# A change to a kernel

A Trainium2 kernel in Tile. Each change is traced through the code before it is run; then its result is given, and at the end why.

## The inputs

From the reference program:

~~~python
D_MODEL = 1024
BATCH = 1
SEQ = 256
DEPTH = 4
N_MIXERS = 3
N_GDN = (DEPTH + 2) // 3
N_SB = (DEPTH + 1) // 3
N_DSA = DEPTH // 3
D_FF = 2816
NORM_EPS = 1e-6
ROPE_THETA = 500000.0
Q_BLOCK = 128
GDN_HEADS = 8
GDN_HEAD_DIM = 128
GDN_DIM = GDN_HEADS * GDN_HEAD_DIM
GDN_CONV = 4
GDN_CHUNK = 64
GDN_IN = 4 * GDN_DIM + 2 * GDN_HEADS
SB_HEADS = 8
SB_HEAD_DIM = 128
SB_DIM = SB_HEADS * SB_HEAD_DIM
DSA_HEADS = 8
DSA_Q_RANK = 384
DSA_KV_RANK = 256
DSA_ROPE_DIM = 32
DSA_NOPE_DIM = 96
DSA_QK_DIM = DSA_ROPE_DIM + DSA_NOPE_DIM
DSA_V_DIM = 128
DSA_IDX_HEADS = 8
DSA_IDX_DIM = 64
DSA_TOPK_MAX = 256
DSA_IN = DSA_Q_RANK + DSA_KV_RANK + DSA_ROPE_DIM + DSA_IDX_DIM + DSA_IDX_HEADS
DEPTH_2 = 2
GRID_W = 64
CTX_LEN = 256
N_SUB = 3
NA_HEADS = 8
NA_HEAD_DIM = 64
NA_KH = 8
NA_KW = 16
ML_HEADS = 4
ML_HEAD_DIM = 128
ML_CHUNK = 128
ROPE_THETA_2 = 10000.0
SG_CHUNK = 128
SG_WIDTH = 2048
SG_GROUPS = 8
NA_WIDTH = NA_HEADS * NA_HEAD_DIM
ML_WIDTH = ML_HEADS * ML_HEAD_DIM
def setup_inputs(seed=0):
    out = dict(first_inputs(seed))
    for name, value in second_inputs(seed + 1).items():
        if name != "x":
            out[name + "_2"] = value
    return out
def setup_inputs(seed=0):
    import zlib
    import numpy as np
    out = dict(_drawn_inputs(seed))
    spreads = {}
    factors = {'dsa_cq_norm': 3.309,
     'dsa_ckv_norm': 8.0,
     'dsa_kidx_norm': 3.391,
     'na_rpb_2': 47.613,
     'ml_head_g_2': 8.0,
     'sg_ln_g_2': 8.0,
     'sg_ln_b_2': 40.959,
     'sg_b_s_2': 3.888}
    for name, (base, spread) in spreads.items():
        noise = np.random.default_rng([zlib.crc32(name.encode()), seed]).standard_normal(out[name].shape)
        drawn = base * np.exp(spread * noise) if base else spread * noise
        out[name] = jnp.asarray(drawn.astype(out[name].dtype))
    for name, factor in factors.items():
        out[name] = (out[name] * factor).astype(out[name].dtype)
    return out
~~~

## The kernel

This version passes the check below. Parts that the changes do not touch are left out, as marked.

~~~python
import math
from contextlib import ExitStack, contextmanager
import numpy as np
import concourse.bacc as bacc
import concourse.bass as bass
import concourse.tile as tile
from concourse import bass_utils, mybir
F32 = mybir.dt.float32
F32R = mybir.dt.float32r
AF = mybir.ActivationFunctionType
ALU = mybir.AluOpType
AX = mybir.AxisListType
PSUM = bass.MemoryType.PSUM
D = 1024
# ... lines 15 to 20 stand in the diff
    for cols in groups:
        width = sum(w for _, w in cols)
        nk = min(2 * (1024 // width), rows // 128)
        out.append([(k0, min(nk, rows // 128 - k0), cols)
                    for k0 in range(0, rows // 128, nk)])
    return out
def weave(main, other, every):
    n = 0
    for _ in main:
        n += 1
        if n % every == 0:
            next(other, None)
    for _ in other:
        pass
# ... lines 35 to 39 left out
def window_bias(rpb):
    rows, width, kw = 4, 64, 16
    cols = np.arange(width)
    first = np.clip(cols - kw // 2, 0, width - kw)
    out = np.full((8, rows, width, rows, width), NEG, rpb.dtype)
    for i in range(rows):
        for a in range(rows):
            for q in range(width):
# ... lines 48 to 50 left out
class Weights:
    def __init__(self, net, name, array, groups):
        rows = array.shape[0]
# ... lines 54 to 58 left out
        for g in self.groups:
            self.first.append(i)
            for k0, nk, cols in g:
                width = sum(w for _, w in cols)
                at = 0
                view = packed[i, :, :nk * width].reshape(128, nk, width)
                for c0, w in cols:
                    view[:, :, at:at + w] = array[k0 * 128:(k0 + nk) * 128, c0:c0 + w].reshape(
                        nk, 128, w).transpose(1, 0, 2)
                    at += w
                i += 1
        self.ap = net.input(name, packed)
class Net:
    def __init__(self, nc, inputs):
# ... lines 73 to 82 stand in the diff
        return self.nc.dram_tensor(name, array.shape, mybir.dt.from_np(array.dtype),
                                   kind="ExternalInput").ap()
    def start(self, tc, ctx):
        self.tc = tc
        nc = self.nc
        pool = lambda name, bufs, **k: ctx.enter_context(tc.tile_pool(name=name, bufs=bufs, **k))
        self.cp = pool("consts", 1)
        self.rawp = pool("raw", 3)
        self.hip = pool("whi", 4)
        self.lop = pool("wlo", 4)
        self.p4 = pool("slot4", 17)
        self.p2 = pool("slot2", 10)
        self.p1 = pool("slot1", 15)
        self.sp = pool("small", 30)
        self.gp = pool("gates", 2)
# ... lines 98 to 104 stand in the diff
        blk = np.arange(32)
        tables = {
            "ident": part == free,
            "ones": np.ones((128, 128)),
            "le": part <= free,
            "lt": part < free,
            "gt": part > free,
            "ge": part >= free,
            "ident32": part % 32 == blk[None, :],
        }
        tables["after"] = (part < free) * NEG
        tables["before"] = (part > free) * NEG
        for b in (1, 2, 4, 8, 16):
            r, c = part % 32 // b, blk[None, :] // b
            tables[f"level{b}"] = (c % 2 == 1) & (r == c - 1)
        width = sum(v.shape[1] for v in tables.values())
        src = self.input("c_tables", np.concatenate([v.astype(np.float32) for v in tables.values()], 1))
        self.tables = self.cp.tile([128, width], F32, name="tables")
        nc.sync.dma_start(self.tables, src)
        at = 0
        for k, v in tables.items():
            setattr(self, k, self.tables[:, at:at + v.shape[1]])
            at += v.shape[1]
        self.mhalf = self.cp.tile([128, 1], F32, name="mhalf")
        nc.vector.memset(self.mhalf, -0.5)
    def t4(self, shape, name="a", dtype=F32):
        return self.p4.tile(shape, dtype, name=self.uid(name), tag="s4")
    def t2(self, shape, name="b", dtype=F32):
        return self.p2.tile(shape, dtype, name=self.uid(name), tag="s2")
    def t1(self, shape, name="c", dtype=F32):
        return self.p1.tile(shape, dtype, name=self.uid(name), tag="s1")
    def ts(self, n, name="s"):
        return self.sp.tile([128, n], F32, name=self.uid(name), tag="sm")
    def bank(self, shape=(128, 512), name="p"):
        return self.ps.tile(list(shape), F32, name=self.uid(name), tag="ps")
    def uid(self, s):
        self.n += 1
        return f"{s}_{self.n}"
    def wload(self, w, g, u0=0, u1=None):
        nc = self.nc
        out = []
        for j, (k0, nk, cols) in list(enumerate(w.groups[g]))[u0:u1]:
            width = sum(c for _, c in cols)
            n = nk * width
            raw = self.rawp.tile([128, 2048], F32, name=self.uid("raw"), tag="raw")
            nc.sync.dma_start(raw[:, :n], w.ap[w.first[g] + j][:, :n])
            step = -(-nk // 2)
            for a in range(0, nk, step):
                kn = min(step, nk - a)
                hi = self.hip.tile([128, kn, width], F32R, name=self.uid("wh"), tag="wh")
                lo = self.lop.tile([128, kn, width], F32R, name=self.uid("wl"), tag="wl")
                part = raw[:, a * width:(a + kn) * width].rearrange("p (k c) -> p k c", k=kn)
                nc.scalar.activation(hi, part, AF.Copy)
                nc.vector.tensor_sub(lo, part, hi)
                out.append((k0 + a, kn, hi, lo))
        return out
    def mm3(self, out, xh, xl, wh, wl, start, stop):
        t = self.nc.tensor
        t.matmul(out, xh, wh, start=start, stop=False)
        t.matmul(out, xh, wl, start=False, stop=False)
        t.matmul(out, xl, wh, start=False, stop=stop)
    def mmk(self, outs, xts, units, c0, c1, first=True, last=True, by_tile=False):
        if by_tile:
            for out, xt in zip(outs, xts):
                self.mmk([out], [xt], units, c0, c1, first, last)
            return
        for j, (k0, nk, hi, lo) in enumerate(units):
            for k in range(nk):
                for out, (xh, xl) in zip(outs, xts):
                    self.mm3(out, xh[:, k0 + k], xl[:, k0 + k], hi[:, k, c0:c1], lo[:, k, c0:c1],
                             first and j == 0 and k == 0,
                             last and j == len(units) - 1 and k == nk - 1)
    def rstd(self, x, n, eps=EPS):
        nc = self.nc
        ss, r = self.ts(1), self.ts(1)
        junk = self.t4([128, x.shape[-1]], "junk")
# ... lines 181 to 187 left out
    def split(self, hi, lo, src):
        self.nc.scalar.activation(hi, src, AF.Copy)
        self.nc.vector.tensor_sub(lo, src, hi)
    def transposed(self, x, nk, gain=None, shift=None, name="xt", into=None):
        nc = self.nc
        hi, lo = into or self.parts(nk, name)
        for k0 in range(0, nk, 4):
            kn = min(4, nk - k0)
            pt = self.bank((128, 4, 128), "pt")
            for k in range(kn):
                nc.tensor.transpose(pt[:, k], x[:, (k0 + k) * 128:(k0 + k + 1) * 128], self.ident)
            if gain is None:
                self.split(hi[:, k0:k0 + kn], lo[:, k0:k0 + kn], pt[:, :kn])
                continue
            if shift is not None:
                full = self.t2([128, 4, 128], "xg")
            for k in range(kn):
                g = gain[:, k0 + k:k0 + k + 1]
                if shift is None:
                    nc.scalar.activation(hi[:, k0 + k], pt[:, k], AF.Copy, scale=g)
                    nc.vector.scalar_tensor_tensor(lo[:, k0 + k], pt[:, k], g, hi[:, k0 + k],
                                                   op0=ALU.mult, op1=ALU.subtract)
                else:
                    b = shift[:, k0 + k:k0 + k + 1]
                    nc.scalar.activation(hi[:, k0 + k], pt[:, k], AF.Identity, scale=g, bias=b)
                    nc.vector.tensor_scalar(full[:, k], pt[:, k], g, b, op0=ALU.mult, op1=ALU.add)
                    nc.vector.tensor_sub(lo[:, k0 + k], full[:, k], hi[:, k0 + k])
        return hi, lo
    def ffn(self, x, xts, rs, wgu, wdn, residual):
        nc = self.nc
        nch = 6
# ... lines 219 to 227 stand in the diff
            else:
                ug = uu = self.wload(wgu, 10)
                width, g0, u0 = 256, 0, 256
            sgs = []
            pgs = [self.bank() for _ in range(NT)]
            self.mmk(pgs, xts, ug, 0, 512, by_tile=c == 0)
            for t in range(NT):
                sg = self.t2([128, width], "sg")
                nc.scalar.activation(sg, pgs[t][:, :width], AF.Silu, scale=1.0 if rs is None else rs[t])
                sgs.append(sg)
            pus = [p[:, width:] for p in pgs]
            if c < 5:
                pus = [self.bank() for _ in range(NT)]
                self.mmk(pus, xts, uu, 0, 512)
            for t in range(NT):
                pu, sg = pus[t], sgs[t]
                h = self.t2([128, width], "h")
                if rs is None:
# ... lines 246 to 248 left out
                hts[c, t] = self.transposed(h, width // 128, name="ht")
        def down(c, n, units, tiles=range(NT)):
            for j, (_, kn, hi, lo) in enumerate(units):
                for k in range(kn):
                    for t in tiles:
                        hh, hl = hts[c, t]
                        kt = kn * j + k
                        s = slice(512 * n, 512 * n + 512) if c == 5 else slice(0, 512)
                        self.mm3(acc[t][n], hh[:, kt], hl[:, kt], hi[:, k, s], lo[:, k, s],
                                 c == 0 and kt == 0, c == 5 and kt == 1)
        chunk(0)
        for c in range(1, nch):
            chunk(c)
            for n in range(2 if c < 5 else 1):
                down(c - 1, n, self.wload(wdn, 2 * (c - 1) + n))
        u4, u5 = self.wload(wdn, 9), self.wload(wdn, 10)
        out = []
        for t in range(NT):
# ... lines 267 to 269 left out
            out.append(residual(x[t], acc[t], t))
        return out
    def accs(self):
        return [[self.acc.tile([128, 512], F32, name=self.uid("acc"), tag="acc") for _ in range(2)]
                for _ in range(NT)]
    def half(self, x, acc, t):
        xn = self.t4([128, D], "x")
        for n in range(2):
            s = slice(n * 512, n * 512 + 512)
            self.nc.vector.scalar_tensor_tensor(xn[:, s], acc[n], 0.5, x[:, s],
                                                op0=ALU.mult, op1=ALU.add)
        return xn
    def ffn_weights(self, name, gu, down):
        groups = []
        for c in range(5):
            groups += [[(512 * c, 512)], [(FF + 512 * c, 512)]]
        groups.append([(2560, 256), (FF + 2560, 256)])
        wgu = Weights(self, name + "_gu", gu, groups)
        wdn = DownWeights(self, name + "_dn", down)
        return wgu, wdn
    def cols(self, name, rows):
        a = np.concatenate([r.reshape(-1, 128) for r in rows], 0).T
        ap = self.input(name, a)
        t = self.cp.tile([128, a.shape[1]], F32, name=name)
        self.nc.sync.dma_start(t, ap)
        return t
    def rms_ffn(self, x, gain, wgu, wdn):
        xts = [self.transposed(x[t], 8, gain) for t in range(NT)]
        rs = [self.rstd(x[t], D) for t in range(NT)]
        return self.ffn(x, xts, rs, wgu, wdn, self.half)
    def load_x(self, name, a):
        ap = self.input(name, a)
        out = []
        for t in range(NT):
            xt = self.t4([128, D], "x")
            self.nc.sync.dma_start(xt, ap[t * 128:(t + 1) * 128])
            out.append(xt)
        return out
    def normed(self, x, gain):
        xts = [self.transposed(x[t], 8, gain) for t in range(NT)]
        rs = [self.rstd(x[t], D) for t in range(NT)]
        self.fresh = True
        return rs, xts
    def project(self, w, g, xts, use, tiles=range(NT)):
        units = self.wload(w, g)
        width = sum(c for _, c in w.groups[g][0][2])
        ps = [self.acc.tile([128, width], F32, name=self.uid("pj"), tag="acc") for _ in tiles]
        self.mmk(ps, [xts[t] for t in tiles], units, 0, width, by_tile=self.fresh)
        self.fresh = False
        for t, p in zip(tiles, ps):
            use(t, p)
    def project_out(self, w, xts, x, residual):
        acc = self.accs()
        for n in range(2):
            last = len(w.groups[n])
            for u in range(0, last, 2):
                units = [(k0 % 8, *more) for k0, *more in self.wload(w, n, u, u + 2)]
                parts = [xt[u // 2] if isinstance(xt, list) else xt for xt in xts]
                self.mmk([a[n] for a in acc], parts, units, 0, 512, u == 0, u + 2 == last,
                         by_tile=n == 1 and u + 2 == last)
        return [residual(x[t], acc[t], t) for t in range(NT)]
    def full(self, x, acc, t):
        xn = self.t4([128, D], "x")
        for n in range(2):
            s = slice(n * 512, n * 512 + 512)
            self.nc.vector.tensor_add(xn[:, s], acc[n], x[:, s])
        return xn
    def halves(self, name, array):
        return Weights(self, name, array, [[(c, 512)] for c in range(0, array.shape[1], 512)])
    @contextmanager
    def table_of_log_and_exp(self, after):
        if self.log_exp is None and after is not None:
            with self.tc.issue_after(after.ins):
                self.log_exp = self.nc.scalar.preload_act_table_set("natural_log_exp_and_others")
        with self.tc.issue_after(self.log_exp.ins):
            yield
    def stick_breaking(self, x, gain, w_in, w_out):
        nc = self.nc
        rs, xts = self.normed(x, gain)
        qt, kt, v = [None] * 2, [None] * 2, [None] * NT
        for t in range(NT):
            v[t] = self.t4([128, 8, 128], "v")
        def heads(g, scale):
            dst = self.t4([128, 4, 256], "qk")
            def use(t, p):
                nat = self.t2([128, 512], "nat")
                nc.scalar.activation(nat, p, AF.Copy, scale=rs[t])
# ... lines 357 to 362 left out
        ots = [self.parts(8, "ot") for _ in range(NT)]
# ... lines 364 to 368 left out
        def breaks(g, h):
            z = self.bank((128, 384), "z")
            nc.tensor.matmul(z[:, :256], kt[g][:, h, :128], qt[g][:, h, :], start=True, stop=True)
            nc.tensor.matmul(z[:, 256:], kt[g][:, h, 128:], qt[g][:, h, 128:], start=True, stop=True)
# ... lines 373 to 391 left out
        def attend(g, h):
# ... lines 393 to 396 left out
            for t in range(NT):
                hi, lo = ots[t]
                self.split(hi[:, hs], lo[:, hs], o[:, t * 128:(t + 1) * 128])
        def values(g):
            def use(t, p):
                nc.scalar.activation(v[t][:, 4 * g:4 * g + 4].rearrange("p a b -> p (a b)"), p,
                                     AF.Copy, scale=rs[t])
            self.project(w_in, 4 + g, xts, use)
# ... lines 405 to 410 stand in the diff
            for h in range(4):
                attend(g, h)
        return self.project_out(w_out, ots, x, self.full)
    def gdn(self, x, gain, j):
        nc, inp = self.nc, self.inputs
        H = 8
        w_in = Weights(self, f"gdn_in{j}", inp["gdn_w_in"][j],
                       [[(c, 512)] for c in range(0, 4096, 512)] + [[(4096, 16)]])
        w_out = self.halves(f"gdn_out{j}", inp["gdn_w_out"][j])
        conv = self.small_input(f"gdn_conv{j}",
                                inp["gdn_conv"][j].reshape(4, 24, 128).transpose(2, 1, 0))
        rows = self.small_input(f"gdn_rows{j}", np.broadcast_to(np.concatenate(
            [inp["gdn_a_log"][j], inp["gdn_dt_bias"][j], inp["gdn_norm"][j]]), (128, 144)))
        a_log, dt_bias, norm = rows[:, :8], rows[:, 8:16], rows[:, 16:]
        rs, xts = self.normed(x, gain)
# ... lines 426 to 454 left out
        for t in range(NT):
            ht = slice(t * 8, t * 8 + 8)
            gm = self.t4([128, H, 128], "gm")
            nc.vector.tensor_mul(gm, self.le[:, None, :].to_broadcast([128, H, 128]), wide(g[:, ht]))
# ... lines 459 to 465 left out
            dec.append(d)
            dec_b.append(db)
        kq = [[self.t4([128, 4, 2, 128], "kq") for _ in range(2)] for _ in range(NT)]
        def conv_group(g6, table, g2=None, which=0):
            nat = [self.t2([128, 512], "nat") for _ in range(NT)]
            def use(t, p):
                nc.scalar.activation(nat[t], p, AF.Copy, scale=rs[t])
            self.project(w_in, g6, xts, use)
            ys = []
            for pr in range(2):
# ... lines 476 to 481 left out
                for c in range(2):
                    taps = conv[:, 4 * g6 + 2 * pr + c, :]
                    nc.scalar.activation(y[:, c], pt[:, c], AF.Copy, scale=taps[:, 3:4])
# ... lines 485 to 487 left out
                with self.tc.issue_after(table.ins):
                    if g2 is None:
                        nc.scalar.activation(y, y, AF.Silu)
                    else:
                        for t in range(NT):
                            nc.scalar.activation(kq[t][g2][:, 2 * pr:2 * pr + 2, which, :],
                                                 y[:, :, t * 128:(t + 1) * 128], AF.Silu)
                ys.append(y)
# ... lines 496 to 519 left out
        def products(g2):
            g4 = slice(4 * g2, 4 * g2 + 4)
# ... lines 522 to 529 left out
            for pr in range(2):
                for t in range(NT):
# ... lines 532 to 535 left out
                    hs = slice(4 * g2 + 2 * pr, 4 * g2 + 2 * pr + 2)
                    nc.vector.tensor_mul(lt_[t][:, hs], pk[:, :, 0], lt_[t][:, hs])
                    nc.vector.tensor_mul(qm[t][:, hs], pk[:, :, 1], qm[t][:, hs])
            nc.vector.tensor_mul(ed[:, g4], ed[:, g4], nk[:, 0])
            pt = self.bank((128, 4, 128), "pt")
            for c in range(4):
                nc.tensor.transpose(pt[:, c], kq[0][g2][:, c, 0, :], self.ident)
            nc.vector.tensor_mul(kd[:, g4], pt, ed[:, g4, None].to_broadcast([128, 4, 128]))
        for g2 in range(2):
            conv_group(2 + g2, e_last, g2, 0)
# ... lines 546 to 551 stand in the diff
        def rest():
            for g2 in range(2):
                ys = conv_group(4 + g2, e_last)
                yield
                for t in range(NT):
                    pt = self.bank((128, 4, 128), "pt")
                    for c in range(4):
                        nc.tensor.transpose(pt[:, c], ys[c // 2][:, c % 2, t * 128:(t + 1) * 128], self.ident)
                    nc.vector.tensor_mul(vn[t][:, 4 * g2:4 * g2 + 4], pt, inv_nk[
                        :, 8 * t + 4 * g2:8 * t + 4 * g2 + 4, None].to_broadcast([128, 4, 128]))
                yield
            for g2 in range(2):
                def use(t, p):
                    zt = zs[t][:, 4 * g2:4 * g2 + 4]
                    with self.tc.issue_after(e_last.ins):
                        nc.scalar.activation(flat(zt), p, AF.Silu, scale=rs[t])
                    nc.vector.tensor_mul(zt, zt, norm[:, None, :].to_broadcast([128, 4, 128]))
# ... lines 569 to 574 stand in the diff
        os_ = vn
# ... lines 576 to 581 stand in the diff
                    ks = self.bank((128, 4, 128), "ks")
                    for h in range(4 * n, 4 * n + 4):
                        nc.tensor.matmul(ks[:, h % 4], key(h, t, 0), state[:, h], start=True, stop=True)
                    rhs = self.t2([128, 4, 128], "r")
                    nc.vector.tensor_mul(rhs, ks, wide4(ec[:, hs]))
                    nc.vector.tensor_sub(rhs, vn[t][:, hs], rhs)
                pu = self.bank((128, 4, 128), "pu")
# ... lines 589 to 604 left out
                if t == 0:
                    nc.scalar.activation(os_[t][:, hs], po, AF.Copy)
# ... lines 607 to 609 left out
        for t in range(NT):
# ... lines 611 to 615 left out
            yts.append(self.transposed(flat(o), 8, name="yt"))
        return self.project_out(w_out, yts, x, self.full)
    def head_rstd(self, o, nh, eps=EPS):
        nc = self.nc
        d = o.shape[-1]
# ... lines 621 to 627 left out
    def inverses(self, lts):
        nc = self.nc
        H = 8
        quads = [slice(32 * c, 32 * c + 32) for c in range(4)]
# ... lines 632 to 642 left out
        for lt in lts:
# ... lines 644 to 646 left out
            diag.append(ld)
            us.append(None)
        for level in (1, 2, 4, 8, 16):
            mask = getattr(self, f"level{level}")
            for t, ld in enumerate(diag):
# ... lines 652 to 655 left out
                else:
                    px, py = self.bank((128, H, 32), "px"), self.bank((128, H, 32), "py")
                    tiles(px, pt, flipped(us[t]))
                    xs = small("xs")
                    nc.scalar.activation(xs, px, AF.Copy)
                    tiles(py, xs, us[t])
                    nc.vector.tensor_sub(new, us[t], py)
                us[t] = new
                yield
        for lt, u32 in zip(lts, us):
            t32 = flipped(u32)
            px, py = self.bank((128, H, 32), "px"), self.bank((128, H, 64), "py")
            xs = small("xs")
# ... lines 669 to 675 left out
            for a, b in pairs:
                nc.scalar.activation(xs[b], px[b], AF.Copy)
            for h in range(H):
                for a, b in pairs:
                    nc.tensor.matmul(py[b, h, :32], u32[b, h], xs[b, h], start=True, stop=True)
                    nc.tensor.matmul(py[a, h, 32:], xs[b, h], u32[b, h], start=True, stop=True)
            for c, q in enumerate(quads):
                at = slice(32 * (c % 2), 32 * (c % 2) + 32)
# ... lines 684 to 689 left out
            yield
            lo, hi = slice(0, 64), slice(64, 128)
            px, py = self.bank((128, H, 64), "px"), self.bank((128, H, 64), "py")
            xs = self.t2([128, H, 64], "xs")
            u = lt
            for h in range(H):
                nc.tensor.matmul(px[hi, h], lt[lo, h, hi], t64[lo, h], start=True, stop=True)
            nc.scalar.activation(xs[hi], px[hi], AF.Copy)
            for h in range(H):
                nc.tensor.matmul(py[lo, h], xs[hi, h], u64[hi, h], start=True, stop=True)
            nc.gpsimd.memset(u[hi, :, lo], 0.0)
            nc.vector.tensor_copy(u[lo, :, lo], u64[lo])
            nc.vector.tensor_copy(u[hi, :, hi], u64[hi])
            nc.vector.tensor_scalar(u[lo, :, hi], py[lo], -1.0, None, op0=ALU.mult)
# ... lines 704 to 711 left out
    def dsa(self, x, gain):
        nc, inp = self.nc, self.inputs
        H, TOPK = 8, 64
# ... lines 715 to 729 left out
        rs, xts = self.normed(x, gain)
# ... lines 731 to 766 left out
        def queries(t, p):
            nc.scalar.activation(cq[t], p, AF.Copy, scale=rs[t])
# ... lines 769 to 774 left out
        def index(t, p):
            qi = self.t2([128, H, 64], "qi")
            nc.scalar.activation(qi.rearrange("p a b -> p (a b)"), p, AF.Copy, scale=rq[t])
# ... lines 778 to 784 left out
        def select(t):
# ... lines 786 to 788 left out
            for h in range(H):
                half = slice(64 * (h % 2), 64 * (h % 2) + 64)
# ... lines 791 to 799 left out
                if h % 4 == 3:
                    yield
# ... lines 802 to 804 left out
            src, dst = score, other
            for _ in range(TOPK // 8):
                m8 = self.ts(8)
                nc.vector.max(m8, src)
                nc.vector.match_replace(dst, m8, src, -3e38)
                src, dst = dst, src
            yield
            pen = keep[:, 0:128] if t == 0 else keep[:, 128:384]
            nc.vector.tensor_scalar(pen, src, -2e38, NEG, op0=ALU.is_gt, op1=ALU.mult)
# ... lines 814 to 820 left out
        qt = [self.t4([128, 4, 256], "qt") for _ in range(2)]
        kt = [self.t4([128, 4, 256], "kt") for _ in range(2)]
        v = [self.t4([128, H, 128], "v") for _ in range(NT)]
        def flip(nat, dst, t, s):
# ... lines 825 to 827 left out
            nc.scalar.activation(dst[:, :, t * 128:(t + 1) * 128], pt, AF.Copy, scale=s)
        def head_queries(g):
            def use(t, p):
                nat, src = self.t2([128, 4, 128], "qn"), self.t1([128, 4, 32], "qs")
                p = p.rearrange("p (a b) -> p a b", a=4)
                nc.scalar.activation(nat, p, AF.Copy, scale=rq[t])
                nc.vector.tensor_copy(src, nat[:, :, :32])
                rotate(nat, src, t, 16, 0)
                flip(nat, qt[g], t, scale)
            self.project(w_uq, g, cqts, use)
        def head_keys(g):
            def use(t, p):
                nat = self.t2([128, 4, 128], "kn")
                nc.scalar.activation(nat[:, :, 32:], p.rearrange("p (a b) -> p a b", a=4), AF.Copy, scale=rkv[t])
                nc.vector.tensor_copy(nat[:, :, :32], krope[:, t, None, :].to_broadcast([128, 4, 32]))
                flip(nat, kt[g], t, 1.0)
            self.project(w_uk, g, ckts, use)
        def head_values(g):
            def use(t, p):
                nc.scalar.activation(v[t][:, 4 * g:4 * g + 4].rearrange("p a b -> p (a b)"), p,
                                     AF.Copy, scale=rkv[t])
            self.project(w_uv, g, ckts, use)
        ots = [self.parts(8, "ot") for _ in range(NT)]
        probs = {}
        def scores(h):
            g, hh = divmod(h, 4)
            z = self.bank((128, 384), "z")
            nc.tensor.matmul(z[:, :128], qt[g][:, hh, :128], kt[g][:, hh, :128], start=True, stop=True)
            nc.tensor.matmul(z[:, 128:], qt[g][:, hh, 128:], kt[g][:, hh, :], start=True, stop=True)
# ... lines 857 to 859 left out
            for t in range(NT):
                c = slice(0, 128) if t == 0 else slice(128, 384)
# ... lines 862 to 864 left out
            for t in range(NT):
                c = slice(0, 128) if t == 0 else slice(128, 384)
                nc.vector.tensor_scalar(s[:, c], s[:, c], d[:, t:t + 1], None, op0=ALU.mult)
        def flips(h):
# ... lines 869 to 873 left out
            nc.scalar.activation(probs[h], pt, AF.Copy)
        def attend(h):
# ... lines 876 to 879 left out
            for t in range(NT):
                hi, lo = ots[t]
                self.split(hi[:, h], lo[:, h], o[:, t * 128:(t + 1) * 128])
        def selections():
            for t in range(NT):
                yield from select(t)
        def heads():
            for make in (head_queries, head_keys, head_values):
                for g in range(2):
# ... lines 889 to 905 stand in the diff
                x = self.stick_breaking(x, gain, self.halves("sb_in", inp["sb_w_in"][j]),
# ... lines 907 to 912 stand in the diff
    def cols_input(self, name, array):
        ap = self.input(name, array)
        t = self.cp.tile(list(array.shape), F32, name=name)
        self.nc.sync.dma_start(t, ap)
# ... lines 917 to 926 stand in the diff
                [inp["b_mod_2"][l].reshape(72, 128).T, inp["norm_g_2"][l].reshape(24, 128).T], 1))
            terms = {0: 9, 1: 0 if l else 5}
            for m in terms:
                if terms[m]:
                    self.mods[l, m] = self.cp.tile([128, 72], F32, name=f"mod{l}{m}")
            sums = {}
            def finish(m, j, n):
                out = self.mods[l, m][:, 24 * j:24 * j + 8 * n]
                p = self.bank((128, 24))[:, :8 * n]
                for q in range(4):
                    nc.tensor.matmul(p[32 * q:32 * q + 32], self.ident32,
                                     sums[m].rearrange("p (c q) -> p q c", q=4)[:, q, :8 * n],
                                     start=True, stop=True)
                nc.vector.tensor_add(out, p, b[:, 24 * j:24 * j + 8 * n])
                s = out[:, 8:16]
                nc.vector.scalar_tensor_tensor(s, s, 1.0, b[:, 72 + 8 * j:80 + 8 * j],
                                               op0=ALU.add, op1=ALU.mult)
            for term in range(9):
                who = [m for m in terms if term < terms[m]]
                if term % 3 == 0:
                    for m in who:
                        sums[m] = self.mp.tile([128, 96], F32, name=self.uid("msum"), tag="ms", bufs=3)
                for n in range(2):
                    accs = [self.mp.tile([128, 512], F32, name=self.uid("ma"), tag="ma") for _ in who]
                    for u, (k0, nk, _) in enumerate(w.groups[2 * term + n]):
                        for a in range(0, nk, 2):
                            raw = self.gp.tile([128, 2, 512], F32, name=self.uid("mr"), tag="gate")
                            nc.sync.dma_start(raw, w.ap[w.first[2 * term + n] + u][
                                :, a * 512:a * 512 + 1024].rearrange("p (k c) -> p k c", k=2))
                            for m, acc in zip(who, accs):
                                for k in range(2):
                                    c = cond[:, 8 * m + k0 + a + k:8 * m + k0 + a + k + 1]
                                    if k0 + a + k == 0:
                                        nc.vector.tensor_scalar(acc, raw[:, k], c, None, op0=ALU.mult)
# ... lines 961 to 976 stand in the diff
        out = self.gp.tile([128, D], F32, name=self.uid("gate"), tag="gate")
        for n in range(2):
            d = self.t2([128, 4, 128], "dg")
            nc.vector.tensor_mul(d, self.ident[:, None, :].to_broadcast([128, 4, 128]),
                                 col[:, 4 * n:4 * n + 4, None].to_broadcast([128, 4, 128]))
            p = self.bank()
# ... lines 983 to 996 stand in the diff
        def residual(x, acc, t):
            xn = self.t4([128, D], "x")
            for n in range(2):
                s = slice(n * 512, n * 512 + 512)
                self.nc.vector.tensor_mul(xn[:, s], acc[n], gate[:, s])
                self.nc.vector.tensor_add(xn[:, s], xn[:, s], x[:, s])
            return xn
        return residual
# ... lines 1005 to 1018 stand in the diff
        x = self.even_mixer(x, ctx, mw)
        x = self.modulated_ffn(x, 0, 0, 2, fw[0, 1])
        x = self.modulated_ffn(x, 1, 0, 0, fw[1, 0])
        x = self.spatial_gating(x)
        x = self.modulated_ffn(x, 1, 0, 2, fw[1, 1])
        return self.final(x, "final_g_2")
    def final(self, x, name):
        nc = self.nc
        g = self.t4([128, D], "fg")
        nc.sync.dma_start(g, self.input(name + "_rows", np.broadcast_to(self.inputs[name], (128, D))))
        out = []
        for t in range(NT):
            r = self.rstd(x[t], D)
            o = self.t4([128, D], "x")
            nc.vector.scalar_tensor_tensor(o, x[t], r, g, op0=ALU.mult, op1=ALU.mult)
            out.append(o)
        return out
    def spatial_gating(self, x):
        nc, inp = self.nc, self.inputs
        w_in = self.halves("sg_in", inp["sg_w_in_2"][0])
        w_out = self.halves("sg_out", inp["sg_w_out_2"][0])
        lng = self.input("sg_ln", np.broadcast_to(
            np.concatenate([inp["sg_ln_g_2"][0], inp["sg_ln_b_2"][0]]), (128, 4096)))
        bs = self.small_input("sg_b", inp["sg_b_s_2"][0].T)
        xts = self.modulated(x, 1, 0, 1)
        self.fresh = True
        ws = self.t4([128, 8, 128], "ws")
        nc.sync.dma_start(ws, self.input("sg_ws", inp["sg_w_s_2"][0].transpose(1, 0, 2)))
        wst = self.t4([128, 8, 128], "wst")
        for n in range(2):
# ... lines 1049 to 1051 left out
            nc.scalar.activation(wst[:, 4 * n:4 * n + 4], pt, AF.Copy)
        uv = [[self.t4([128, 1024], "uv") for _ in range(4)] for _ in range(NT)]
# ... lines 1054 to 1059 left out
        gain = [self.t4([128, 1024], "lng") for _ in range(2)]
        bias = [self.t4([128, 1024], "lnb") for _ in range(2)]
# ... lines 1062 to 1064 left out
        yts = [[None, None] for _ in range(NT)]
        for t in range(NT):
# ... lines 1067 to 1073 left out
            for n in range(2):
# ... lines 1075 to 1078 left out
                for h in range(2):
                    pm = self.bank()
                    for g in range(2):
                        c = slice(256 * g, 256 * g + 256)
# ... lines 1083 to 1091 left out
    def even_weights(self):
        inp = self.inputs
        w = Weights(self, "mix_in", inp["mix_w_in_2"][0],
                    [[(c, 512)] for c in range(0, 3584, 512)] + [[(3584, 16)]])
        b = self.cols_input("ml_gate_b", np.broadcast_to(inp["ml_gate_b_2"][0].reshape(16), (128, 16)))
# ... lines 1097 to 1115 left out
    def even_context(self, xc, mw):
        nc = self.nc
        w, b = mw
        xts = self.modulated(xc, 0, 1, 1)
# ... lines 1120 to 1124 left out
        vb = [self.t4([128, 4, 129], "vbx") for _ in range(NT)]
        self.project(w, 1, xts, lambda t, p: self.flipped_heads(p, kx, t, 1.0))
        self.project(w, 2, xts, lambda t, p: nc.scalar.activation(vx[:, t], p, AF.Copy))
        self.project(w, 4, xts, lambda t, p: nc.scalar.activation(
            kb[:, t].rearrange("p a b -> p (a b)"), p, AF.Copy, scale=128 ** -0.5))
        def values(t, p):
            nc.vector.memset(vb[t][:, :, 128:], 1.0)
            nc.scalar.activation(vb[t][:, :, :128], p.rearrange("p (a b) -> p a b", a=4), AF.Copy)
# ... lines 1133 to 1174 left out
        nc.scalar.activation(nat, p, AF.Copy, scale=scale)
# ... lines 1176 to 1181 left out
    def even_mixer(self, x, ctx, mw):
        nc, inp = self.nc, self.inputs
# ... lines 1184 to 1194 left out
        xts = self.modulated(x, 0, 0, 1)
# ... lines 1196 to 1203 left out
        def rotated(dst, scale):
            def use(t, p):
                src, nat = self.t2([128, 4, 64, 2], "src"), self.t2([128, 4, 64, 2], "nat")
# ... lines 1207 to 1370 left out
        def att_read(i):
# ... lines 1372 to 1381 left out
            if h % 2:
                for t in range(NT):
                    hi, lo = ots[t]
                    self.split(hi[:, j], lo[:, j], o[:, t * 128:(t + 1) * 128])
        for t in range(NT):
# ... lines 1387 to 1389 left out
            hi, lo = ots[t]
# ... lines 1391 to 1405 left out
def launch(inputs, program, out_shapes):
    nc = bacc.Bacc("TRN2", target_bir_lowering=False, num_devices=1)
    net = Net(nc, inputs)
    outs = [nc.dram_tensor(f"out_{i}", s, F32, kind="ExternalOutput").ap()
# ... lines 1410 to 1415 left out
def kernel(**inputs):
    inputs = {name: np.asarray(a) for name, a in inputs.items()}
# ... lines 1418 to 1423 left out
~~~

## The check

Each version is built for the chip and then run in the instruction-level simulator with its race detector on. The run must end, and the outputs must be finite and agree with the reference within bounds. A version can fail by a data race, a semaphore race, a deadlock, NaN or inf, wrong values, a read of memory that it has not written, or a refusal by the build. The simulator fills memory that was never written with NaN and refuses most reads of bytes that still belong to an earlier tile. Tile gives a tile its slot at its first write; tiles of one tag take their slots in the order in which the code first writes them, while other ready work may be reordered; a deadlock over slots is found when the kernel is built.

## Change 1, to the kernel above

~~~diff
--- before.py
+++ after.py
@@ -15,6 +15,8 @@
 NT = 2
 FF = 2816
 EPS = 1e-6
+FILL = (1, 0, 1, 2, 4)
+QUOTA = (2, 1, 1, 2)
 NEG = -1e30
 def units_of(rows, groups):
     out = []
@@ -73,10 +75,11 @@
         self.nc = nc
         self.inputs = inputs
         self.arrays = {}
-        self.n = 0
+        self.n = self.quota = 0
+        self.ticks = 6
         self.mods = {}
         self.fresh = False
-        self.background = iter(())
+        self.background = self.filler = iter(())
     def input(self, name, array):
         array = np.ascontiguousarray(array)
         self.arrays[name] = array
@@ -98,7 +101,6 @@
         self.mp = pool("modacc", 2)
         self.acc = pool("acc", 4, space=PSUM)
         self.cx = pool("context", 6)
-        self.cx.tile([128, D], F32, name="probe", tag="cx")
         self.ps = pool("ps", 4, space=PSUM)
         i = np.arange(128)
         part, free = i[:, None], i[None, :]
@@ -219,9 +221,9 @@
         acc = self.accs()
         hts = {}
         def chunk(c):
-            if c:
-                for _ in range(4):
-                    next(self.background, None)
+            for n in range(self.ticks if c else 0):
+                if next(self.background, True) and c == 5:
+                    break
             if c < 5:
                 ug, uu = self.wload(wgu, 2 * c), self.wload(wgu, 2 * c + 1)
                 width, g0, u0 = 512, 0, 0
@@ -405,6 +407,7 @@
         for g in range(2):
             qt[g] = heads(g, 128 ** -0.5)
             kt[g] = heads(2 + g, 1.0)
+            self.fill(FILL[3])
             skewed(4, lambda h: breaks(g, h), lambda h: weights(g, h))
         for g in range(2):
             values(g)
@@ -546,6 +549,7 @@
             squares(g2, 0)
             conv_group(g2, e_last, g2, 1)
             squares(g2, 1)
+            self.fill(FILL[0])
             products(g2)
         vn = [self.t4([128, H, 128], "vn") for _ in range(NT)]
         zs = [self.t4([128, H, 128], "z") for _ in range(NT)]
@@ -569,6 +573,7 @@
                 self.project(w_in, 6 + g2, xts, use)
                 yield
         weave(self.inverses(lt_), rest(), 2)
+        self.fill(FILL[1])
         wide4 = lambda a: a[:, :, None].to_broadcast([128, 4, 128])
         state = self.t4([128, H, 128], "state")
         inv = us = lt_
@@ -576,6 +581,7 @@
         key = lambda h, t, which: kq[t][h // 4][:, h % 4, which, :]
         for t in range(NT):
             for n in range(2):
+                self.fill(FILL[2])
                 hs = slice(4 * n, 4 * n + 4)
                 rhs = vn[t]
                 if t:
@@ -889,17 +895,19 @@
                     make(g)
                     yield
         weave(heads(), selections(), 1)
+        self.fill(FILL[4])
         skewed(H, scores, flips, attend)
         return self.project_out(w_out, ots, x, self.full)
     def first_block(self, x):
         inp = self.inputs
-        self.background = self.modulation()
+        self.prepare()
         for i in range(4):
             kind, j = i % 3, i // 3
             gains = self.cols(f"gains{i}", [inp["ffn1_norm"][i], inp["mix_norm"][i], inp["ffn2_norm"][i]])
             before = self.ffn_weights(f"ffn1_{i}", inp["ffn1_w_gu"][i], inp["ffn1_w_down"][i])
             x = self.rms_ffn(x, gains[:, :8], *before)
             gain = gains[:, 8:16]
+            self.quota, self.ticks = QUOTA[i], 5
             if kind == 0:
                 x = self.gdn(x, gain, j)
             elif kind == 1:
@@ -907,6 +915,8 @@
                                         self.halves("sb_out", inp["sb_w_out"][j]))
             else:
                 x = self.dsa(x, gain)
+            while self.quota:
+                self.fill()
             after = self.ffn_weights(f"ffn2_{i}", inp["ffn2_w_gu"][i], inp["ffn2_w_down"][i])
             x = self.rms_ffn(x, gains[:, 16:], *after)
         return self.final(x, "final_norm")
@@ -917,10 +927,10 @@
         return t
     def modulation(self):
         nc, inp = self.nc, self.inputs
+        yield True
         cond = self.cols_input("cond", np.concatenate(
             [inp["c_2"].reshape(8, 128).T, inp["c_ctx_2"].reshape(8, 128).T], 1))
         nc.scalar.activation(cond, cond, AF.Silu)
-        yield
         for l in range(2):
             w = Weights(self, f"w_mod{l}", inp["w_mod_2"][l], [[(c, 512)] for c in range(0, 9216, 512)])
             b = self.cols_input(f"b_mod{l}", np.concatenate(
@@ -961,16 +971,19 @@
                                     else:
                                         nc.vector.scalar_tensor_tensor(acc, raw[:, k], c, acc,
                                                                        op0=ALU.mult, op1=ALU.add)
-                            yield
+                            if k0 + a < 6:
+                                yield False
                     for m, acc in zip(who, accs):
                         flip = self.mp.tile([128, 512], F32, name=self.uid("mf"), tag="mf", bufs=1)
                         nc.vector.transpose(flip, acc)
                         at = 16 * (term % 3 * 2 + n)
                         nc.vector.tensor_reduce(sums[m][:, at:at + 16],
                                                 flip.rearrange("p (b j) -> p b j", j=32), axis=AX.X, op=ALU.add)
-                for m in who:
-                    if term % 3 == 2 or term == terms[m] - 1:
-                        finish(m, term // 3, term % 3 + 1)
+                    if n:
+                        for m in who:
+                            if term % 3 == 2 or term == terms[m] - 1:
+                                finish(m, term // 3, term % 3 + 1)
+                    yield True
     def gate_rows(self, l, m, j):
         nc = self.nc
         col = self.mods[l, m][:, 24 * j + 16:24 * j + 24]
@@ -983,14 +996,77 @@
             nc.tensor.matmul(p, self.ones, d.rearrange("p a b -> p (a b)"), start=True, stop=True)
             nc.scalar.activation(out[:, 512 * n:512 * n + 512], p, AF.Copy, scale=1.0 if j == 1 else 0.5)
         return out
-    def modulated(self, x, l, m, j):
+    def fill(self, n=1):
+        for _ in range(n):
+            if self.quota and next(self.filler, True):
+                self.quota -= 1
+    def context_ffn(self, wgu, wdn):
+        nc = self.nc
+        src = self.input("ctx", self.inputs["ctx_2"][0])
+        def load(t):
+            x = self.t4([128, D], "cx")
+            nc.sync.dma_start(x, src[t * 128:(t + 1) * 128])
+            return x
+        part = lambda shape, dtype: self.cx.tile(shape, dtype, name=self.uid("cx"), tag="cx")
+        xts = [(part([128, 8, 128], F32R), part([128, 8, 128], F32R)) for _ in range(NT)]
+        self.modulated([load(t) for t in range(NT)], 0, 1, 0, xts)
+        out = [part([128, D], F32) for _ in range(NT)]
+        yield False
+        def product(g):
+            ps = [self.acc.tile([128, 512], F32, name=self.uid("cp"), tag="acc") for _ in range(NT)]
+            self.mmk(ps, xts, self.wload(wgu, g), 0, 512)
+            return ps
+        for c in range(6):
+            width = 512 if c < 5 else 256
+            sgs = [self.mp.tile([128, width], F32, name=self.uid("cs"), tag="ma") for _ in range(NT)]
+            ps = product(2 * c)
+            for t in range(NT):
+                nc.scalar.activation(sgs[t], ps[t][:, :width], AF.Silu)
+            ps = [p[:, width:] for p in ps]
+            if c < 5:
+                yield False
+                ps = product(2 * c + 1)
+            hts = []
+            for t in range(NT):
+                nc.vector.tensor_mul(sgs[t], ps[t], sgs[t])
+                ht = self.gp.tile([128, 2, width // 128, 128], F32R, name=self.uid("ch"), tag="gate")
+                hts.append(self.transposed(sgs[t], width // 128, into=(ht[:, 0], ht[:, 1])))
+            yield False
+            units = None
+            for n in range(2):
+                if units is None or c < 5:
+                    units = self.wload(wdn, 2 * c + n)
+                ps = [self.acc.tile([128, 512], F32, name=self.uid("cd"), tag="acc") for _ in range(NT)]
+                s = slice(512 * n, 512 * n + 512)
+                for j, (_, kn, hi, lo) in enumerate(units):
+                    for k in range(kn):
+                        for t in range(NT):
+                            hh, hl = hts[t]
+                            kt = kn * j + k
+                            w = s if c == 5 else slice(0, 512)
+                            self.mm3(ps[t], hh[:, kt], hl[:, kt], hi[:, k, w], lo[:, k, w],
+                                     kt == 0, kt == width // 128 - 1)
+                for t in range(NT):
+                    if c == 0:
+                        nc.scalar.activation(out[t][:, s], ps[t], AF.Copy)
+                    else:
+                        nc.vector.tensor_add(out[t][:, s], ps[t], out[t][:, s])
+                if c < 5:
+                    yield n == 1
+        gate = self.gate_rows(0, 1, 0)
+        for t in range(NT):
+            x = load(t)
+            nc.vector.tensor_mul(out[t], out[t], gate)
+            nc.vector.tensor_add(out[t], out[t], x)
+        self.context = out
+    def modulated(self, x, l, m, j, into=(None, None)):
         xts = []
         for t in range(NT):
             r = self.rstd(x[t], D)
             xs = self.t4([128, D], "xs")
             self.nc.vector.tensor_scalar(xs, x[t], r, None, op0=ALU.mult)
             mod = self.mods[l, m][:, 24 * j:24 * j + 16]
-            xts.append(self.transposed(xs, 8, mod[:, 8:], mod[:, :8]))
+            xts.append(self.transposed(xs, 8, mod[:, 8:], mod[:, :8], into=into[t]))
         return xts
     def gated(self, l, m, j):
         gate = self.gate_rows(l, m, j)
@@ -1005,14 +1081,19 @@
     def modulated_ffn(self, x, l, m, j, weights):
         xts = self.modulated(x, l, m, j)
         return self.ffn(x, xts, None, *weights, self.gated(l, m, j))
+    def prepare(self):
+        inp = self.inputs
+        self.fw = {(l, i): self.ffn_weights(f"ffn_2_{l}{i}", inp["ffn_w_in_2"][l, i], inp["ffn_w_out_2"][l, i])
+                   for l in range(2) for i in range(2)}
+        self.background = self.modulation()
+        self.filler = self.context_ffn(*self.fw[0, 0])
     def second_block(self, x):
         nc, inp = self.nc, self.inputs
-        fw = {(l, i): self.ffn_weights(f"ffn_2_{l}{i}", inp["ffn_w_in_2"][l, i], inp["ffn_w_out_2"][l, i])
-              for l in range(2) for i in range(2)}
-        for _ in self.background:
-            pass
-        xc = self.load_x("ctx", inp["ctx_2"][0])
-        xc = self.modulated_ffn(xc, 0, 1, 0, fw[0, 0])
+        fw = self.fw
+        for rest in (self.background, self.filler):
+            for _ in rest:
+                pass
+        xc = self.context
         mw = self.even_weights()
         ctx = self.even_context(xc, mw)
         x = self.modulated_ffn(x, 0, 0, 0, fw[0, 0])
~~~

### Trace

1. The diff, in order.
 - Constants `FILL` and `QUOTA`; `Net` gains `quota`, `ticks` and `filler`.
 - The `probe` tile of pool `context` (tag `cx`, 6 slots) goes.
 - `chunk` runs `self.ticks` background steps and may break at c == 5.
 - `fill` calls in `stick_breaking`, `gdn` (three places) and `dsa`.
 - `first_block` calls `prepare`, sets quota and ticks, and drains the quota after each mixer.
 - `modulation` yields False or True at new places, and `finish` moves under `if n`.
 - `context_ffn` is new: tags `cx`, `ma`, `gate`, `acc`, `s4`, plus `ps`, `s2`, `sm`, `raw`, `wh` and `wl` through helpers.
 - `modulated` gets `into`; `second_block` drains both generators and takes `self.context`.

2. Does the context FFN start before its modulation exists? `modulated(..., 0, 1, 0, xts)` reads columns 0 to 15 of `mods[0, 1]`, and `gate_rows(0, 1, 0)` reads 16 to 23. `finish` writes all 24 at `term % 3 == 2`, so at term 2, n = 1.
 - A 512-wide group of 1024 rows has nk = 4, so k0 = 0, 4 and a = 0, 2: `k0 + a` = 0, 2, 4, 6. The first three yield False, then one True ends the half-term: 4 steps.
 - Terms 0 to 2 are 6 half-terms, 24 steps, plus the opening `yield True`: 25.
 - In the first FFN `ticks` is 6: chunks 1 to 4 give 24 steps, and chunk 5's first step, number 25, returns True and breaks.
 
 Term 2 is therefore finished exactly before the mixer of block 0. The write precedes the read, under the same tile.

3. Can the background be suspended inside a half-term while the filler uses the same tags? Both use `ma` (2 slots) and `gate` (2 slots), and the background's `accs` hold both `ma` slots while a half-term is open. With `ticks` = 5, chunks 1 to 4 give 20 steps, five half-terms ending on True; chunk 5 takes 4 more, the fourth True, and breaks. Every FFN from a boundary ends at a boundary. At that True the accs have been transposed and reduced, and the raws read. After exhaustion `next` returns the default True. No `ma` or `gate` tile is pending in a mixer.

4. The opposite: is the filler suspended holding `sgs` or `hts` when an FFN resumes the background? `while self.quota: self.fill()` runs until a True, and True comes only from `yield n == 1` after the second down product, or from exhaustion. There `sgs` and `hts` have had their last readers traced. The quotas 2 + 1 + 1 + 2 = 6 match chunks 0 to 4 by True and chunk 5 by exhaustion. Exhaustion returns the default True, so the loop ends.

5. Slots inside the filler.
 - `cx`: four F32R parts of 8 × 128 × 4 = 4096 bytes and two F32 outputs of 4096 bytes make six, the pool's count. The removed probe was also 4096 bytes, so space does not grow.
 - `ma`: two `sgs` of at most 2048 bytes. The next chunk writes new ones only after the old pair's transposes.
 - `gate`: two `ht` of 2 × 4 × 128 × 4 = 4096 bytes. Later raws or the final gate wait on down matmuls that stand earlier.
 - `acc`: each product takes 2 of 4 banks and reads them before the following yield.
 - `hip`, `lop`: an up product makes 4 tiles each, all used in that product. Down makes 2.

6. Does `s4` (17 slots) overflow at `self.fill(FILL[0])`? The first filler step holds two loads and one junk or `xs`, three at its peak: after `xs` for t = 0 its load is free. At this place `vn` and `zs`, four `s4` tiles, have not been written. Later in `rest` those four are live while `xts`, `kq`, `x` and the decay tiles still have readers. That later set already has to fit, and the early set plus three is smaller. The second half of `kq` has not even been written at g2 = 0. The total itself cannot be formed from the printed lines, but the comparison closes the question.

7. Where do the other fills land? In `gdn`, two fills before `products` do the modulation and chunk 0's gate product; the four in the state loop need only banks, `ma`, `gate` and weights. The call stands before `rhs` and `ks` are made, so no half-used bank of that iteration is open. In `stick_breaking` the fill stands between `kt[g]` and `skewed`, after projections have been consumed. In `dsa`, four fills do chunk 4's gate, up and two down steps. Chunk 5 and the final loads come in the drain after `project_out`, where the mixer's tiles are past their last use.

8. Chunk arithmetic. For c < 5, down units have kn = 2, j = 0, 1: kt = 0..3, start at 0, stop at 3 = 512 / 128 − 1. For c = 5, group 10 is 1024 wide: step 1, kn = 1, kt = 0, 1, stop at 1, with columns `s` for n = 0, 1 and `units` reused. This agrees with `down` in `ffn`. Each `ps[t]` is its own 2 KiB bank, so a start flag cannot clear another group's bits, as the Trainium skill's PSUM page requires. Group 10 of `wgu` puts 256 gate and 256 up columns together, and the code splits at `width`.

9. Operands and values. `tensor_mul(sgs[t], ps[t], sgs[t])` has one PSUM input, which the PSUM page of the Trainium skill permits on VectorE. `out[t][:, s]` is copied at c = 0 and added afterwards, so nothing unwritten is read. `gate_rows` with j = 0 scales by 0.5, as the former `gated(0, 1, 0)` did, and x is loaded again before the add.

10. Silu in mixers: can it run under the wrong activation table? `preload_act_table_set` fixes one set, and the filler's Silu may fall behind it without `issue_after`. The Trainium skill's ScalarE page says a compiler pass puts a load before every activation that needs one; this costs time, not values.

11. Names and final readers. `prepare` sets `self.fw` before either generator runs. `second_block` drains background, then filler, so the terms for `even_context` exist. `self.context` is assigned at exhaustion and its two tiles keep `cx` slots until read. `into=(None, None)` leaves the old path of `transposed` unchanged. `fresh` is not touched by the filler.

12. No fault was found. The riskiest access is the read of `mods[0, 1]` by the first fill; the 25-step count with the break at c == 5 closes it. Residual doubt is slot pressure in omitted mixer lines. The forecast is that it passes.

Verdict before the run: it passes the check (chance of passing: 87 in 100).

### Result

The version passed the check.

## Why change 1 passed

A near version read memory that it had not written, or went out of bounds:

~~~text
RuntimeError: Attempt to read data for sbuf tensor mod01_348 (id: 52) accessed memory that's uninitialized
~~~

From that version to this one:

~~~diff
--- before.py
+++ after.py
@@ -77,4 +77,5 @@
         self.arrays = {}
         self.n = self.quota = 0
+        self.ticks = 6
         self.mods = {}
         self.fresh = False
@@ -221,5 +222,5 @@
         hts = {}
         def chunk(c):
-            for n in range(5 if c else 0):
+            for n in range(self.ticks if c else 0):
                 if next(self.background, True) and c == 5:
                     break
@@ -907,5 +908,5 @@
             x = self.rms_ffn(x, gains[:, :8], *before)
             gain = gains[:, 8:16]
-            self.quota = QUOTA[i]
+            self.quota, self.ticks = QUOTA[i], 5
             if kind == 0:
                 x = self.gdn(x, gain, j)
~~~

It could most easily have broken at the first `fill` in `gdn`, where `modulated(..., 0, 1, 0, xts)` reads `mods[0, 1]`. `finish` writes the columns read there only at `term % 3 == 2` with `n` = 1, the sixth half-term. Each half-term takes four steps (three `yield False`, one `yield True`), and the opening `yield True` adds one: 25 steps.

With `for n in range(self.ticks if c else 0)` and `self.ticks = 6`, chunks 1 to 4 of the first FFN take 24. Chunk 5 takes the 25th, which yields True and breaks. `finish` has therefore been traced before the mixer starts.

The near version had `range(5 if c else 0)`. Chunks 1 to 4 took 20 steps, and chunk 5's first step, the 21st, ended half-term five with True and broke. `finish` for term 2 had not been traced, so the fill's read came first. The message names `mod01_348`, which is `mods[0, 1]`, as uninitialized.

Lowering `ticks` to 5 afterwards is safe: 20 steps are five half-terms, and chunk 5 takes four more and breaks on a True. The deciding rule, that generator steps fix which write is traced first, comes from the code; the message confirms the failing read.

On a chip. No chip run of this version is shown, and a pass in the simulator leaves that open.

The trace in hindsight. Step 2 decided it, and its 25-step count recounts correctly.

Step 7 is false: "four fills do chunk 4's gate, up and two down steps". Quotas 2 and 1 have finished chunks 0 to 2, so `dsa` runs chunk 3. "Chunk 5 and the final loads come in the drain" is also false. In the fourth block, six `gdn` fills do chunk 4 in four steps, then chunk 5 in two; the last ends the filler inside the state loop. There "need only banks, `ma`, `gate` and weights" fails, since `load(t)` takes `s4` and `gate_rows` takes `s2`.

Step 6 did not weigh those loads. Step 3's "hold both `ma` slots" is true only for terms 0 to 4 of l = 0, where `who` has two members; later half-terms hold one. Step 8's `wdn` widths rest on the unprinted `DownWeights`. The pass settles the slot doubt for this build.

To carry over. When generator steps interleave producer and consumer work, count the steps to the yield after the producer's final write, including opening and early-break yields, and compare with the steps taken before the first consumer read. Then replay the schedule per block to see which stage each call really runs.
